# Reordered opening products of the split projections, with later constant fills on the Pool queue in the mLSTM and GLA stages

A Trainium2 kernel in raw Bass, reviewed for correctness before it was run.

## The reference

~~~python
import math
import jax
import jax.numpy as jnp
from jax import lax
import numpy as np
D_MODEL = 1024
BATCH = 1
SEQ = 1024
DEPTH = 2
GRID_W = 64
CTX_LEN = 256
D_MIX = D_MODEL
GROUP_W = D_MIX // 4
A_HEADS = 4
A_DV = GROUP_W // A_HEADS
A_DK = A_DV // 2
B_HEADS = 4
B_DH = GROUP_W // B_HEADS
CONV_W = 3
C_HEADS = 4
C_DV = GROUP_W // C_HEADS
C_DK = C_DV // 2
GLA_RANK = 16
GLA_TAU = 16.0
D_HEADS = 4
D_KV = 2
D_GROUP = D_HEADS // D_KV
D_HD = GROUP_W // D_HEADS
WINDOW = 128
BLOCK = 128
CHUNK = 64
ROPE_THETA = 10000.0
EPS = 1e-6
F32 = jnp.float32
SPLIT_SIZES = (
    A_HEADS * 2 * A_DK, A_HEADS * 2 * A_DK, A_HEADS * A_DV,
    B_HEADS * B_DH, B_HEADS * B_DH, B_HEADS * B_DH, 4 * B_HEADS, B_HEADS * B_DH,
    C_HEADS * C_DK, C_HEADS * C_DK, C_HEADS * C_DV, 2 * GLA_RANK,
    D_HEADS * D_HD, D_KV * D_HD, D_KV * D_HD,
    D_MIX,
)
N_IN = sum(SPLIT_SIZES)
kernel_name = 'hybrid_parallel_heads_diffusion_block'
def rmsnorm(x, g):
    xf = x.astype(F32)
    y = xf * lax.rsqrt(jnp.mean(xf * xf, axis=-1, keepdims=True) + EPS)
    return (y * g.astype(F32)).astype(x.dtype)
def split_cols(p):
    outs, start = [], 0
    for size in SPLIT_SIZES:
        outs.append(p[..., start:start + size])
        start += size
    return outs
def _rotate(xh, ang):
    x1, x2 = jnp.split(xh, 2, axis=-1)
    cos, sin = jnp.cos(ang), jnp.sin(ang)
    return jnp.concatenate([x1 * cos - x2 * sin, x1 * sin + x2 * cos], axis=-1)
def axial_rope(x, rows, cols):
    hd = x.shape[-1]
    nq = hd // 4
    inv = ROPE_THETA ** (-jnp.arange(nq, dtype=F32) / nq)
    shp = (x.shape[1],) + (1,) * (x.ndim - 3) + (nq,)
    ang_r = (rows.astype(F32)[:, None] * inv).reshape(shp)
    ang_c = (cols.astype(F32)[:, None] * inv).reshape(shp)
    xf = x.astype(F32)
    out = jnp.concatenate([_rotate(xf[..., :hd // 2], ang_r), _rotate(xf[..., hd // 2:], ang_c)], axis=-1)
    return out.astype(x.dtype)
def short_conv(x, w, b):
    ch = x.shape[-1]
    y = lax.conv_general_dilated(x, w.reshape(CONV_W, 1, ch).astype(x.dtype), (1,),
                                 [((CONV_W - 1) // 2, CONV_W // 2)],
                                 dimension_numbers=('NWC', 'WIO', 'NWC'), feature_group_count=ch)
    return y + b.astype(x.dtype)
def _to_chunks(a):
    bsz, nh, t = a.shape[:3]
    a = a.reshape((bsz, nh, t // CHUNK, CHUNK) + a.shape[3:])
    return jnp.moveaxis(a, 2, 0)
def chunked_scan(step, state, seqs):
    t = seqs[0].shape[2]
    state, hs = lax.scan(step, state, tuple(_to_chunks(a) for a in seqs))
    hs = jnp.moveaxis(hs, 0, 2)
    return hs.reshape(hs.shape[:2] + (t,) + hs.shape[4:]), state
def bidir(step, init, ctx_f, lat_f, ctx_b, lat_b):
    flip = lambda seqs: tuple(jnp.flip(a, 2) for a in seqs)
    hc_f, st_f = chunked_scan(step, init, ctx_f)
    hl_f, _ = chunked_scan(step, st_f, lat_f)
    hc_b, st_b = chunked_scan(step, init, flip(ctx_b))
    hl_b, _ = chunked_scan(step, st_b, flip(lat_b))
    return hl_f + jnp.flip(hl_b, 2), hc_f + jnp.flip(hc_b, 2)
def _mlstm_step(state, xs):
    cmat, nvec, m = state
    q, k, v, li, lf = xs
    ln = q.shape[2]
    tril = jnp.tril(jnp.ones((ln, ln), dtype=bool))
    b = jnp.cumsum(lf, axis=-1)
    d = jnp.where(tril, b[..., :, None] - b[..., None, :] + li[..., None, :], -jnp.inf)
    m_inter = b + m[..., None]
    m_t = jnp.maximum(m_inter, jnp.max(d, axis=-1))
    w = jnp.exp(d - m_t[..., None])
    g_inter = jnp.exp(m_inter - m_t)
    s = jnp.einsum('bhtd,bhsd->bhts', q, k) * w
    num = jnp.einsum('bhts,bhsv->bhtv', s, v) + g_inter[..., None] * jnp.einsum('bhvd,bhtd->bhtv', cmat, q)
    nq = jnp.sum(s, axis=-1) + g_inter * jnp.einsum('bhd,bhtd->bht', nvec, q)
    h = num / jnp.maximum(jnp.abs(nq), jnp.exp(-m_t))[..., None]
    b_end = b[..., -1]
    g = b_end[..., None] - b + li
    m_new = jnp.maximum(b_end + m, jnp.max(g, axis=-1))
    w_end = jnp.exp(g - m_new[..., None])
    decay = jnp.exp(b_end + m - m_new)
    cmat = decay[..., None, None] * cmat + jnp.einsum('bhs,bhsv,bhsd->bhvd', w_end, v, k)
    nvec = decay[..., None] * nvec + jnp.einsum('bhs,bhsd->bhd', w_end, k)
    return (cmat, nvec, m_new), h
def _gla_step(smat, xs):
    q, k, v, la = xs
    ln = q.shape[2]
    tril = jnp.tril(jnp.ones((ln, ln), dtype=bool))
    bc = jnp.cumsum(la, axis=2)
    inter = jnp.einsum('bhtd,bhdv->bhtv', q * jnp.exp(bc), smat)
    rel = jnp.where(tril[:, :, None], bc[:, :, :, None, :] - bc[:, :, None, :, :], -jnp.inf)
    a = jnp.einsum('bhtd,bhtsd,bhsd->bhts', q, jnp.exp(rel), k)
    o = inter + jnp.einsum('bhts,bhsv->bhtv', a, v)
    b_end = bc[:, :, -1]
    smat = jnp.exp(b_end)[..., None] * smat + jnp.einsum('bhsd,bhsv->bhdv', k * jnp.exp(b_end[:, :, None] - bc), v)
    return smat, o
def diff_attention(pl, pc, qn_g, kn_g, lam_p, subln_g, lam_init, rows, cols, with_ctx):
    (ql, kl, vl), (qc, kc, vc) = pl, pc
    bsz, t = ql.shape[:2]
    lc = qc.shape[1]
    def heads(q, k, v, n):
        q = rmsnorm(q.reshape(bsz, n, A_HEADS, 2, A_DK), qn_g)
        k = rmsnorm(k.reshape(bsz, n, A_HEADS, 2, A_DK), kn_g)
        return q, k, v.reshape(bsz, n, A_HEADS, A_DV)
    ql, kl, vl = heads(ql, kl, vl, t)
    ql = axial_rope(ql, rows, cols)
    kl = axial_rope(kl, rows, cols)
    qc, kc, vc = heads(qc, kc, vc, lc)
    lp = lam_p.astype(F32)
    lam = jnp.exp(jnp.sum(lp[0] * lp[1])) - jnp.exp(jnp.sum(lp[2] * lp[3])) + lam_init
    scale = A_DK ** -0.5
    def attend(q, k, v):
        s = jnp.einsum('bqhcd,bkhcd->bhcqk', q, k).astype(F32) * scale
        p = jax.nn.softmax(s, axis=-1)
        a = p[:, :, 0] - lam * p[:, :, 1]
        return jnp.einsum('bhqk,bkhd->bqhd', a, v.astype(F32))
    k_all = jnp.concatenate([kc, kl], axis=1)
    v_all = jnp.concatenate([vc, vl], axis=1)
    nb = t // BLOCK
    qb = jnp.moveaxis(ql.reshape(bsz, nb, BLOCK, A_HEADS, 2, A_DK), 1, 0)
    ol = lax.map(lambda qblk: attend(qblk, k_all, v_all), qb)
    ol = jnp.moveaxis(ol, 0, 1).reshape(bsz, t, A_HEADS, A_DV)
    def finish(o):
        return (rmsnorm(o, subln_g) * (1.0 - lam_init)).reshape(o.shape[0], o.shape[1], A_HEADS * A_DV)
    out_c = finish(attend(qc, kc, vc)) if with_ctx else None
    return finish(ol), out_c
def mlstm_mixer(pl, pc, conv_w, conv_b, gate_b, outn_g, with_ctx):
    def prep(q, k, v, gt, o):
        bsz, t = q.shape[:2]
        qk = jax.nn.silu(short_conv(jnp.concatenate([q, k], axis=-1), conv_w, conv_b))
        q, k = jnp.split(qk, 2, axis=-1)
        th = lambda a: a.reshape(bsz, t, B_HEADS, B_DH).transpose(0, 2, 1, 3).astype(F32)
        pre = gt.reshape(bsz, t, 4, B_HEADS).astype(F32) + gate_b.astype(F32)
        pre = pre.transpose(2, 0, 3, 1)
        base = (th(q), th(k) * B_DH ** -0.5, th(v))
        fwd = base + (pre[0], jax.nn.log_sigmoid(pre[1]))
        bwd = base + (pre[2], jax.nn.log_sigmoid(pre[3]))
        return fwd, bwd, o
    lat_f, lat_b, o_l = prep(*pl)
    ctx_f, ctx_b, o_c = prep(*pc)
    bsz = o_l.shape[0]
    init = (jnp.zeros((bsz, B_HEADS, B_DH, B_DH), F32), jnp.zeros((bsz, B_HEADS, B_DH), F32),
            jnp.zeros((bsz, B_HEADS), F32))
    hl, hc = bidir(_mlstm_step, init, ctx_f, lat_f, ctx_b, lat_b)
    def finish(h, o):
        h = rmsnorm(jnp.swapaxes(h, 1, 2), outn_g)
        return h.reshape(h.shape[0], h.shape[1], B_HEADS * B_DH) * jax.nn.sigmoid(o.astype(F32))
    out_c = finish(hc, o_c) if with_ctx else None
    return finish(hl, o_l), out_c
def gla_mixer(pl, pc, wg, bg, outn_g, with_ctx):
    def prep(q, k, v, lr):
        bsz, t = q.shape[:2]
        th = lambda a, dd: a.reshape(bsz, t, C_HEADS, dd).transpose(0, 2, 1, 3).astype(F32)
        lr = lr.reshape(bsz, t, 2, GLA_RANK).astype(F32)
        la = jax.nn.log_sigmoid(jnp.einsum('btzr,zrk->btzk', lr, wg.astype(F32)) + bg.astype(F32)) / GLA_TAU
        base = (th(q, C_DK) * C_DK ** -0.5, th(k, C_DK), th(v, C_DV))
        return base + (th(la[:, :, 0], C_DK),), base + (th(la[:, :, 1], C_DK),)
    lat_f, lat_b = prep(*pl)
    ctx_f, ctx_b = prep(*pc)
    bsz = pl[0].shape[0]
    init = jnp.zeros((bsz, C_HEADS, C_DK, C_DV), F32)
    hl, hc = bidir(_gla_step, init, ctx_f, lat_f, ctx_b, lat_b)
    def finish(h):
        h = rmsnorm(jnp.swapaxes(h, 1, 2), outn_g)
        return h.reshape(h.shape[0], h.shape[1], C_HEADS * C_DV)
    out_c = finish(hc) if with_ctx else None
    return finish(hl), out_c
def window_gqa(pl, pc, qn_g, kn_g, sink, rows, cols, with_ctx):
    (ql, kl, vl), (qc, kc, vc) = pl, pc
    bsz, t = ql.shape[:2]
    lc = qc.shape[1]
    ql = axial_rope(rmsnorm(ql.reshape(bsz, t, D_KV, D_GROUP, D_HD), qn_g), rows, cols)
    kl = axial_rope(rmsnorm(kl.reshape(bsz, t, D_KV, D_HD), kn_g), rows, cols)
    vl = vl.reshape(bsz, t, D_KV, D_HD)
    qc = rmsnorm(qc.reshape(bsz, lc, D_KV, D_GROUP, D_HD), qn_g)
    kc = rmsnorm(kc.reshape(bsz, lc, D_KV, D_HD), kn_g)
    vc = vc.reshape(bsz, lc, D_KV, D_HD)
    scale = D_HD ** -0.5
    sk = sink.astype(F32).reshape(D_KV, D_GROUP, 1, 1)
    nb = t // BLOCK
    pad = ((0, 0), (WINDOW, WINDOW), (0, 0), (0, 0))
    kb = jnp.pad(kl, pad).reshape(bsz, nb + 2, BLOCK, D_KV, D_HD)
    vb = jnp.pad(vl, pad).reshape(bsz, nb + 2, BLOCK, D_KV, D_HD)
    kw = jnp.concatenate([kb[:, :-2], kb[:, 1:-1], kb[:, 2:]], axis=2)
    vw = jnp.concatenate([vb[:, :-2], vb[:, 1:-1], vb[:, 2:]], axis=2)
    qb = ql.reshape(bsz, nb, BLOCK, D_KV, D_GROUP, D_HD)
    s_loc = jnp.einsum('bnqhgd,bnkhd->bnhgqk', qb, kw).astype(F32) * scale
    a_idx = jnp.arange(BLOCK)[:, None]
    j_idx = jnp.arange(3 * BLOCK)[None, :]
    kpos = jnp.arange(nb)[:, None, None] * BLOCK - WINDOW + j_idx[None]
    band = (j_idx - a_idx >= 0) & (j_idx - a_idx <= 2 * WINDOW)
    valid = band[None] & (kpos >= 0) & (kpos < t)
    s_loc = jnp.where(valid[None, :, None, None], s_loc, -jnp.inf)
    s_ctx = jnp.einsum('bnqhgd,bchd->bnhgqc', qb, kc).astype(F32) * scale
    logits = jnp.concatenate([s_loc, s_ctx, jnp.broadcast_to(sk, s_loc.shape[:-1] + (1,))], axis=-1)
    p = jax.nn.softmax(logits, axis=-1)
    o = (jnp.einsum('bnhgqk,bnkhd->bnqhgd', p[..., :3 * BLOCK], vw.astype(F32))
         + jnp.einsum('bnhgqc,bchd->bnqhgd', p[..., 3 * BLOCK:3 * BLOCK + lc], vc.astype(F32)))
    out_l = o.reshape(bsz, t, D_HEADS * D_HD)
    out_c = None
    if with_ctx:
        s = jnp.einsum('bqhgd,bkhd->bhgqk', qc, kc).astype(F32) * scale
        lg = jnp.concatenate([s, jnp.broadcast_to(sk, s.shape[:-1] + (1,))], axis=-1)
        pc_ = jax.nn.softmax(lg, axis=-1)
        out_c = jnp.einsum('bhgqk,bkhd->bqhgd', pc_[..., :lc], vc.astype(F32)).reshape(bsz, lc, D_HEADS * D_HD)
    return out_l, out_c
def setup_inputs(seed: int = 0) -> dict:
    key = jax.random.key(seed)
    ks = jax.random.split(key, 24)
    nrm = lambda k, shape, s: s * jax.random.normal(k, shape, F32)
    gain = lambda k, shape: 1.0 + 0.1 * jax.random.normal(k, shape, F32)
    f_bias = jnp.linspace(3.0, 6.0, B_HEADS, dtype=F32)
    zb = jnp.zeros((B_HEADS,), F32)
    gate_base = jnp.stack([zb, f_bias, zb, f_bias])
    return {
        'x': nrm(ks[0], (BATCH, SEQ, D_MODEL), 1.0),
        'c': nrm(ks[1], (BATCH, D_MODEL), 1.0),
        'ctx': nrm(ks[2], (BATCH, CTX_LEN, D_MODEL), 1.0),
        'c_ctx': nrm(ks[3], (D_MODEL,), 1.0),
        'w_mod': nrm(ks[4], (DEPTH, D_MODEL, 3 * D_MODEL), 0.5 * D_MODEL ** -0.5),
        'b_mod': nrm(ks[5], (DEPTH, 3 * D_MODEL), 0.02),
        'norm_g': gain(ks[6], (DEPTH, D_MODEL)),
        'w_in': nrm(ks[7], (DEPTH, D_MODEL, N_IN), D_MODEL ** -0.5),
        'w_out': nrm(ks[8], (DEPTH, D_MIX, D_MODEL), D_MIX ** -0.5),
        'a_qn': gain(ks[9], (DEPTH, A_DK)),
        'a_kn': gain(ks[10], (DEPTH, A_DK)),
        'a_lam': nrm(ks[11], (DEPTH, 4, A_DK), 0.1),
        'a_subln': gain(ks[12], (DEPTH, A_DV)),
        'b_conv_w': nrm(ks[13], (DEPTH, CONV_W, 2 * B_HEADS * B_DH), CONV_W ** -0.5),
        'b_conv_b': nrm(ks[14], (DEPTH, 2 * B_HEADS * B_DH), 0.02),
        'b_gate_b': gate_base + nrm(ks[15], (DEPTH, 4, B_HEADS), 0.1),
        'b_outn': gain(ks[16], (DEPTH, B_DH)),
        'c_wg': nrm(ks[17], (DEPTH, 2, GLA_RANK, C_HEADS * C_DK), GLA_RANK ** -0.5),
        'c_bg': nrm(ks[18], (DEPTH, 2, C_HEADS * C_DK), 0.1),
        'c_outn': gain(ks[19], (DEPTH, C_DV)),
        'd_qn': gain(ks[20], (DEPTH, D_HD)),
        'd_kn': gain(ks[21], (DEPTH, D_HD)),
        'd_sink': nrm(ks[22], (DEPTH, D_HEADS), 0.5),
    }
def reference(x, c, ctx, c_ctx, w_mod, b_mod, norm_g, w_in, w_out, a_qn, a_kn, a_lam, a_subln,
              b_conv_w, b_conv_b, b_gate_b, b_outn, c_wg, c_bg, c_outn, d_qn, d_kn, d_sink):
    t = x.shape[1]
    rows_n = t // GRID_W
    rows = jnp.repeat(jnp.arange(rows_n, dtype=jnp.int32), GRID_W)
    cols = jnp.tile(jnp.arange(GRID_W, dtype=jnp.int32), rows_n)
    s_lat = jax.nn.silu(c)
    s_ctx = jax.nn.silu(c_ctx)
    for l in range(DEPTH):
        with_ctx = l < DEPTH - 1
        sh, sc, gt = jnp.split(s_lat @ w_mod[l] + b_mod[l], 3, axis=-1)
        sh_c, sc_c, gt_c = jnp.split(s_ctx @ w_mod[l] + b_mod[l], 3, axis=-1)
        hx = rmsnorm(x, norm_g[l]) * (1.0 + sc[:, None]) + sh[:, None]
        hc = rmsnorm(ctx, norm_g[l]) * (1.0 + sc_c) + sh_c
        px = split_cols(hx @ w_in[l])
        pcx = split_cols(hc @ w_in[l])
        lam_init = 0.8 - 0.6 * math.exp(-0.3 * l)
        a_l, a_c = diff_attention(px[0:3], pcx[0:3], a_qn[l], a_kn[l], a_lam[l], a_subln[l], lam_init,
                                  rows, cols, with_ctx)
        b_l, b_c = mlstm_mixer(px[3:8], pcx[3:8], b_conv_w[l], b_conv_b[l], b_gate_b[l], b_outn[l], with_ctx)
        c_l, c_c = gla_mixer(px[8:12], pcx[8:12], c_wg[l], c_bg[l], c_outn[l], with_ctx)
        d_l, d_c = window_gqa(px[12:15], pcx[12:15], d_qn[l], d_kn[l], d_sink[l], rows, cols, with_ctx)
        y = jnp.concatenate([a_l, b_l, c_l, d_l], axis=-1).astype(x.dtype) * jax.nn.silu(px[15])
        x = x + gt[:, None] * (y @ w_out[l])
        if with_ctx:
            yc = jnp.concatenate([a_c, b_c, c_c, d_c], axis=-1).astype(ctx.dtype) * jax.nn.silu(pcx[15])
            ctx = ctx + gt_c * (yc @ w_out[l])
    return x
_drawn_inputs = setup_inputs
def setup_inputs(seed=0):
    import zlib
    import numpy as np
    out = dict(_drawn_inputs(seed))
    spreads = {}
    factors = {'ctx': 2.869,
     'b_mod': 2.915,
     'a_qn': 8.0,
     'a_kn': 8.0,
     'a_lam': 7.266,
     'a_subln': 6.166,
     'b_conv_b': 8.0,
     'b_outn': 6.611,
     'c_bg': 8.0,
     'c_outn': 4.083,
     'd_qn': 8.0,
     'd_kn': 8.0,
     'd_sink': 8.0}
    for name, (base, spread) in spreads.items():
        noise = np.random.default_rng([zlib.crc32(name.encode()), seed]).standard_normal(out[name].shape)
        drawn = base * np.exp(spread * noise) if base else spread * noise
        out[name] = jnp.asarray(drawn.astype(out[name].dtype))
    for name, factor in factors.items():
        out[name] = (out[name] * factor).astype(out[name].dtype)
    return out
~~~

## The kernel before

This version passed the check below.

Parts that the change does not touch are left out, as marked.

~~~python
from contextlib import ExitStack
import numpy as np
import concourse.bass as bass
from concourse import mybir
F32 = mybir.dt.float32
F32R = mybir.dt.float32r
ALU = mybir.AluOpType
ACT = mybir.ActivationFunctionType
AX = mybir.AxisListType
P = 128
DEPTH = 2
D = 1024
KT = D // P
CTX = 256
SEQ = 1024
T = CTX + SEQ
NT = T // P
NC = CTX // P
GRID_W = 64
HEADS = 4
DH = 64
GW = HEADS * DH
RANK = 16
TAU = 16.0
EPS = 1e-6
NEG = -1e30
LA_MIN = -19.0
BANK = 512
ROWS = 36
LANES = 104
BLOCKS = [(0, 512), (512, 512), (1024, 256)]
A0, B0, C0, D0, G0 = 0, 768, 1808, 2352, 2864
A_QK, A_V = (A0, 512), (A0 + 512, 256)
B_QK, B_V, B_G, B_O = (B0, 512), (B0 + 512, 256), B0 + 768, (B0 + 784, 256)
C_QK, C_V, C_LR = (C0, 256), (C0 + 256, 256), (C0 + 512, 32)
SLAB_W = [512] * 4 + [272, 512, 288, 256, 512, 256, 512, 256, 512, 512] + [512] * 2 + [512] * 2
SLAB_AT = [sum(SLAB_W[:i]) * KT for i in range(len(SLAB_W) + 1)]
(S_BV, S_BQK, S_CV, S_CQK, S_AQK, S_AV, S_D, S_BO, S_G0, S_G1) = range(4, 14)
S_OUT = 14
S_MG = 16
NSLAB = len(SLAB_W)
RING = 2
PARTS = 4
BY_PART = (S_CV, S_AQK, S_G1, S_OUT)
PAR = {}
# ... lines 46 to 51 left out
NPAR = _at
CST = {}
# ... lines 54 to 60 left out
NCST = _at
NFIRST = CST["pair_sum"][1]
# ... lines 63 to 72 left out
def layer_program(nc, dram):
    ctx = ExitStack()
    with ctx:
        def keep(name, shape, dt=F32):
            return ctx.enter_context(nc.sbuf_tensor(name, shape, dt))
        def stage_tensor(name, shape, dt=F32):
            return nc.sbuf_tensor(f"{name}_{env['layer']}", shape, dt)
        def signal(name):
            s = stage_ctx[-1].enter_context(nc.semaphore(f"{name}_{env['layer']}", num=first_free + len(stage_sems)))
# ... lines 82 to 84 left out
        ps = ctx.enter_context(nc.psum_tensor("ps", [P, 8, BANK], F32))
# ... lines 86 to 94 left out
        setup_sem = [Signal(ctx.enter_context(nc.semaphore(n))) for n in ("const_loaded", "c_loaded", "setup_act", "setup_dve", "first_const_loaded")]
        loaded = [Signal(ctx.enter_context(nc.semaphore(f"slab{i}_loaded"))) for i in range(NSLAB)]
        d_loaded = [Signal(ctx.enter_context(nc.semaphore(f"slab_d_part{i}_loaded"))) for i in range(PARTS)]
        slab_used = Signal(ctx.enter_context(nc.semaphore("slab_used")))
        ahead = [Signal(ctx.enter_context(nc.semaphore(n))) for n in ("next_par_loaded", "next_slab0_loaded", "next_slab1_loaded")]
        fetched = [Signal(ctx.enter_context(nc.semaphore(f"x_low{b}_loaded"))) for b in range(8)]
# ... lines 101 to 158 left out
def setup(nc, env, sems):
    dram = env["dram"]
    const_loaded, c_loaded, act_done, dve_done = sems
    with ExitStack() as own, nc.Block() as block:
        craw = own.enter_context(nc.sbuf_tensor("craw", [P, KT, 2], F32))
        csig = own.enter_context(nc.sbuf_tensor("csig", [P, KT, 2], F32))
# ... lines 165 to 277 left out
def stage_norm(nc, env):
# ... lines 279 to 284 left out
    SLOTS = 4
# ... lines 286 to 331 left out
class LowParts:
# ... lines 333 to 340 left out
    def fetch(self, pool, i):
        k, t0, m = self.steps[i]
        pool.dma_start(self.slots[self.plan[i]][:, 0:m], low_part(self.env, k, slice(t0, t0 + m)))\
            .then_inc(self.env["fetched"][self.plan[i]].sem, 16)
    def wait(self, pe, i):
        b = self.plan[i]
        pe.wait_ge(self.env["fetched"][b].sem, self.at[b] + 16 * (self.nth[i] + 1))
    def part(self, i, toks):
        return self.slots[self.plan[i]][:, toks]
class KeptLowParts:
# ... lines 351 to 365 left out
    def landed(self, engine, n):
        b = n % len(self.sems)
        engine.wait_ge(self.sems[b].sem, self.at[b] + 16 * (n // len(self.sems) + 1))
    def wait(self, pe, i):
        n = self.loads.index(self.steps[i])
        if self.steps.index(self.steps[i]) == i:
            self.landed(pe, n)
    def part(self, i, toks):
        k, t0, _ = self.steps[i]
        return self.x[:, k, t0 - self.t0 + toks.start:t0 - self.t0 + toks.stop]
class SplitProduct:
    AHEAD = 4
    def __init__(self, nc, env, own, name, groups, bufs=None, more=(), last=0):
        self.env, self.groups = env, groups
        self.steps = [(g, k) for g in range(len(groups)) for k in range(KT)]
        self.first = [sum(len(q[5]) for q in groups[:g]) for g in range(len(groups) + 1)]
        self.sets = [g for g, q in enumerate(groups) if g == 0 or groups[g - 1][0:3] != q[0:3]]
        self.w_high, self.weights, self.used, self.ready, self.read = (
            env["signal"](f"{name}_{n}") for n in ("w_hi", "w_parts", "parts_used", "sum_ready", "sum_read"))
        toks, cols = max(q[4] for q in groups), max(q[2] for q in groups)
        reads = [(k, *groups[g][3:5]) for g, k in self.steps]
        if bufs:
            x = own.enter_context(env["sbuf"](f"{name}_xl", [P, bufs, toks], F32R))
            slots = [x[:, b, :] for b in range(bufs)] + list(more)
            n = len(reads) - last
            self.x_lo = LowParts(env, reads, slots, [i % len(slots) for i in range(n)] + [i % bufs for i in range(last)])
        else:
            self.x_lo = KeptLowParts(env, own, f"{name}_xl", reads)
        self.w_hi = own.enter_context(env["sbuf"](f"{name}_wh", [P, KT, cols], F32R))
    def wait_used(self, engine, i):
        g, k = self.steps[i]
        if k == KT - 1:
            engine.wait_ge(self.ready.sem, self.first[g + 1])
        else:
            engine.wait_ge(self.used.sem, (KT - 1) * g + k + 1)
    def set_of(self, g):
        return max(i for i, at in enumerate(self.sets) if at <= g)
    def weight(self, g, k, of="ring"):
        s, c0, w = self.groups[g][0:3]
        return slab(self.env, s, of)[:, k, c0:c0 + w]
    def due(self, i):
        ahead = range(min(self.AHEAD, len(self.steps))) if i == 0 else ()
        return [self.steps[n] for n in (*ahead, i + self.AHEAD) if n < len(self.steps) and self.steps[n][0] in self.sets]
    def wait_slab(self, engine, g, k):
        s = self.groups[g][0]
        if s == S_D:
            if g == 0 and k % (KT // PARTS) == 0:
                engine.wait_ge(self.env["d_loaded"][k * PARTS // KT].sem, 16)
        elif k == 0 and (g == 0 or self.groups[g - 1][0] != s):
            wait_loaded(engine, self.env, s)
    def high(self, act, i):
        for g, k in self.due(i):
            self.wait_slab(act, g, k)
            if g > 0:
                self.wait_used(act, KT * (g - 1) + k)
            act.activation(self.w_hi[:, k, 0:self.groups[g][2]], self.weight(g, k), ACT.Copy).then_inc(self.w_high.sem, 1)
    def low(self, dve, i):
        for g, k in self.due(i):
            self.wait_slab(dve, g, k)
            w = self.weight(g, k)
            dve.wait_ge(self.w_high.sem, KT * self.set_of(g) + k + 1)
            dve.tensor_tensor(self.weight(g, k, "ring_lo"), w, self.w_hi[:, k, 0:self.groups[g][2]].bitcast(F32), ALU.subtract)\
               .then_inc(self.weights.sem, 1)
    def fetch(self, pool, i):
        n = self.x_lo.before(i)
        if n is not None:
            self.wait_used(pool, n)
        self.x_lo.fetch(pool, i)
    def release(self, engine, g):
        engine.wait_ge(self.ready.sem, self.first[g + 1])
        engine.sem_inc(self.env["slab_used"].sem, 1)
    def multiply(self, pe, i, banks=8):
        g, k = self.steps[i]
        _, _, cols_of, t0, _, sums = self.groups[g]
        pe.wait_ge(self.weights.sem, KT * self.set_of(g) + k + 1)
        self.x_lo.wait(pe, i)
        w_lo = self.weight(g, k, "ring_lo")
        for a, (channels, cols, toks, rows, width) in enumerate(sums):
            n = self.first[g] + a
            if k == 0 and n >= banks:
                pe.wait_ge(self.read.sem, n - banks + 1)
            out = self.env["ps"][0:rows, n % banks, 0:width]
            w = [self.w_hi[:, k, cols], w_lo[:, cols]]
            x = [self.env["h_hi"][:, k, t0 + toks.start:t0 + toks.stop], self.x_lo.part(i, toks)]
            for j, (p, q) in enumerate(((0, 0), (0, 1), (1, 0))):
                left, right = (w[p], x[q]) if channels else (x[p], w[q])
                last = pe.matmul(out, left, right, start=k == 0 and j == 0, stop=k == KT - 1 and j == 2)
            if k == KT - 1:
                last.then_inc(self.ready.sem, 1)
        if k < KT - 1:
            last.then_inc(self.used.sem, 1)
def channel_sums(chunks, blocks):
    t0 = blocks[0][0]
    return [(True, slice(c * P, (c + 1) * P), slice(b[0] - t0, b[0] - t0 + b[1]), P, b[1]) for c in range(chunks) for b in blocks]
def token_sums(cols, tiles):
    return [(False, slice(0, cols), slice(a * P, (a + 1) * P), P, cols) for a in range(tiles)]
def by_head(env, k):
    return env["yT"][:, k:k + 2, :].rearrange("p a t -> p (a t)").rearrange("p (t h d) -> p t h d", t=NT, h=HEADS)
def scan_order(way):
    return list(range(NT)) if way == 0 else list(range(NC - 1, -1, -1)) + list(range(NT - 1, NC - 1, -1))
UNITS = [(way, i, scan_order(way)[i]) for i in range(NT) for way in range(2)]
def second_visit(u):
    return any(UNITS[n][2] == UNITS[u][2] for n in range(u))
def stage_mlstm(nc, env):
    ps, signal, yT, ring = (env[n] for n in ("ps", "signal", "yT", "ring"))
    outer = ExitStack()
    with outer:
        v1 = outer.enter_context(env["sbuf"]("b_v", [P, NT, HEADS, DH + 1], F32))
        qkT = outer.enter_context(env["sbuf"]("b_qkT", [P, 4, T], F32))
        early = fp32r_view(nc, f"b_early_{env['layer']}", [P, 4, T])
        cols = ring[:, S_CV % RING, KT * SLAB_W[S_CV]:KT * SLAB_W[S_CV] + 4 * LANES].rearrange("p (q r) -> p q r", q=4)
        lane_at = lambda i: yT[0:LANES, 0, i * P:(i + 1) * P]
        g_a, g_b, g_t, g_c, g_e, g_m, g_cm, g_inter, g_floor, g_end = (lane_at(i) for i in range(10))
        row_b = yT[0:ROWS, 3, :]
        ends = outer.enter_context(env["sbuf"]("b_ends", [ROWS, 4, NT], F32))
        decay = outer.enter_context(env["sbuf"]("b_decay", [P, 4, NT], F32))
        conv_in = [yT[:, c, :] for c in (1, 2, 6, 7)]
        ktm = yT[:, 4:6, :].rearrange("p a t -> p (a t)").rearrange("p (t c) -> p t c", t=NT)
        hB = yT[:, 0:2, :].rearrange("p a t -> p (a t)").rearrange("p (t h d) -> p t h d", t=NT, h=HEADS)
        gt = yT[:, 7, 0:2 * P].rearrange("p (q r) -> p q r", q=2)
        gt_of = lambda t: gt.rearrange("p q (w r) -> p q w r", w=2)[:, :, :, 4 * t:4 * t + 4]
        mod_w = yT[:, :, :].rearrange("p a t -> p (a t)")[:, 0:2 * KT * 512].rearrange("p (s k n) -> p s k n", s=2, k=KT)
        (act_s, act_l, dv, conv_ready, silu_ready, gates_turned, ends_cut, ends_mm, peaks_ready, back_mm, lanes_ready, lane_exps,
         lanes_turned, lanes_kept, row_moved, middle, turned, turned_kept, v_ones, mod_cleared, mod_mm, mod_kept) = (
            signal(n) for n in ("b_sigmoid", "b_logs", "b_dve", "b_conv", "b_silu", "b_gates_turned", "b_ends_cut", "b_ends_mm",
                                "b_peaks", "b_back_mm", "b_lanes", "b_lane_exps", "b_lanes_turned", "b_lanes_kept", "b_row_moved", "b_middle",
                                "b_turned", "b_turned_kept", "b_ones",
                                "b_mod_cleared", "b_mod_mm", "b_mod_kept"))
        HT = T // 2
        WV = GW + 4 * HEADS
        groups = [(S_BV, 0, WV, h * HT, HT, token_sums(WV, NT // 2)) for h in range(2)] + \
            [(S_BQK, c0, GW, 0, T, channel_sums(2, BLOCKS)) for c0 in (GW, 0)]
        BANKS = 6
        with ExitStack() as own, nc.Block() as block:
            proj = SplitProduct(nc, env, own, "b_proj", groups, 3, [early[:, c, :] for c in range(2)], 3)
            BY_ACT = (2, 3, 1)
            cw = W(env, "conv_w").rearrange("p (c j) -> p c j", c=4)
            cut_at = own.enter_context(env["sbuf"]("b_cut", [P, 2, NT], F32))
            back = own.enter_context(env["sbuf"]("b_back", [P, 2, NT], F32))
            lane_ends = own.enter_context(env["sbuf"]("b_lane_ends", [P, 2], F32))
            WAYS = ((slice(0, 4 * NT), P - 1), (slice(64, 64 + 4 * NT), 0))
            @block.sync
            def _(sp):
                for n in range(2 * PARTS):
                    i, ks = n // PARTS, slice(n % PARTS * KT // PARTS, (n % PARTS + 1) * KT // PARTS)
                    proj.wait_used(sp, n)
                    at = SLAB_AT[S_MG + i]
                    src = env["dram"]["w"][env["layer"] * P:(env["layer"] + 1) * P, at + ks.start * 512:at + ks.stop * 512]
                    sp.dma_start(mod_w[:, i, ks, :].rearrange("p k n -> p (k n)"), src).then_inc(env["loaded"][S_MG + i].sem, 16)
                def move_rows():
                    sp.wait_ge(v_ones.sem, 4)
                    sp.wait_ge(lanes_ready.sem, 1)
                    for way in range(2):
                        for t in range(NT):
                            sp.dma_start(row_b[32 * way:32 * way + HEADS, t * P:(t + 1) * P],
                                         g_cm[64 * way + HEADS * t:64 * way + HEADS * (t + 1), :]).then_inc(row_moved.sem, 16)
                proj.release(sp, 1)
                for part in range(PARTS):
                    proj.wait_used(sp, 2 * KT + 2 * part)
                    load_part(sp, env, S_CV, part)
                move_rows()
                proj.release(sp, 3)
                load_slabs(sp, env, S_CQK, S_CQK + 1)
                sp.wait_ge(row_moved.sem, 2 * NT * 16)
            @block.gpsimd
            def _(pool):
                pool.memset(v1[:, :, :, DH:DH + 1], 1.0).then_inc(v_ones.sem, 1)
                pool.wait_ge(v_ones.sem, 1)
                pool.memset(yT[:, 7, 0:2 * P], 0.0).then_inc(v_ones.sem, 1)
                for i, (g, k) in enumerate(proj.steps):
                    proj.fetch(pool, i)
                    if (g, k) == (2, 2):
                        pool.wait_ge(mod_mm.sem, 2)
                        pool.wait_ge(v_ones.sem, 2)
                        pool.memset(yT[:, 0, :], 0.0).then_inc(v_ones.sem, 1)
                        pool.wait_ge(v_ones.sem, 3)
                        pool.memset(yT[:, 3, :], 0.0).then_inc(v_ones.sem, 1)
                pool.wait_ge(v_ones.sem, 4)
            @block.tensor
            def _(pe):
                def turn_gates():
                    pe.wait_ge(proj.read.sem, NT)
                    pe.wait_ge(mod_kept.sem, 2)
                    for q in range(2):
                        last = pe.transpose(ps[0:LANES, 6, q * P:(q + 1) * P], gt[:, q, 0:LANES], C(env, "ident"))
                    last.then_inc(gates_turned.sem, 1)
                def ends_by_row():
                    pe.wait_ge(ends_cut.sem, 4)
                    pe.matmul(ps[0:ROWS, 7, 0:2 * NT], C(env, "lane_row", LANES), cut_at[0:LANES, :, :].rearrange("p a t -> p (a t)"),
                              start=True, stop=True).then_inc(ends_mm.sem, 1)
                def back_to_lanes():
                    pe.wait_ge(peaks_ready.sem, 1)
                    pe.matmul(ps[0:LANES, 7, P:P + 2 * NT], C(env, "row_lane", ROWS),
                              ends[:, 0:3:2, :], start=True, stop=True, skip_group_check=True).then_inc(back_mm.sem, 1)
                def turn_lanes():
                    pe.wait_ge(lane_exps.sem, 4)
                    pe.wait_ge(lanes_ready.sem, 1)
                    for q, x in enumerate((g_a, g_inter, g_floor, g_end)):
                        last = pe.transpose(ps[:, 6, q * LANES:(q + 1) * LANES], x, C(env, "ident")[0:LANES, 0:LANES])
                    last.then_inc(lanes_turned.sem, 1)
                    sel = C(env, "sel_pair", ROWS).rearrange("p (a b) -> p a b", a=4)
                    for i in range(4):
                        last = pe.matmul(ps[:, 7, i * NT:(i + 1) * NT], sel[:, i, :], ends[:, 3, :], start=True, stop=True)
                    last.then_inc(lanes_turned.sem, 1)
                for i, (g, k) in enumerate(proj.steps):
                    proj.multiply(pe, i, BANKS)
                    if g == 1 and k in (5, 6):
                        pe.wait_ge(env["const_loaded"].sem, 16)
                        pe.wait_ge(mod_cleared.sem, 2)
                        pe.wait_ge(env["loaded"][S_MG + k - 5].sem, 16 * PARTS)
                        modulate(pe, env, mod_w[:, k - 5, :, :], k + 1).then_inc(mod_mm.sem, 1)
                    if (g, k) == (2, 1):
                        turn_gates()
                    if (g, k) == (2, 4):
                        ends_by_row()
                    if (g, k) == (2, 6):
                        back_to_lanes()
                    if (g, k) == (3, 1):
                        turn_lanes()
                pe.wait_ge(lanes_kept.sem, 2)
                pe.wait_ge(silu_ready.sem, 2)
                for n in range(NT // 2):
                    if n >= 2:
                        pe.wait_ge(turned_kept.sem, n - 1)
                    for i in range(4):
                        t, c = 2 * n + i // 2, i % 2
                        last = pe.transpose(ps[:, 6 + n % 2, i * P:(i + 1) * P], qkT[:, 2 + c, t * P:(t + 1) * P], C(env, "ident"))
                    last.then_inc(turned.sem, 1)
            @block.scalar
            def _(act):
                def keep(n):
                    act.wait_ge(proj.ready.sem, n + 1)
                    bank = ps[:, n % BANKS, :]
                    if n < NT:
                        act.activation(v1[:, n, :, 0:DH], bank[:, 0:GW].rearrange("p (h d) -> p h d", h=HEADS), ACT.Copy)
                        if n == 0:
                            act.wait_ge(v_ones.sem, 2)
                        ins = act.activation(gt_of(n), bank[:, GW:WV].rearrange("p (q w r) -> p q w r", q=2, w=2), ACT.Copy)
                    else:
                        c, b = (2, 3, 0, 1)[(n - NT) // 3], BLOCKS[(n - NT) % 3]
                        if n == NT:
                            act.wait_ge(gates_turned.sem, 1)
                        ins = act.activation(conv_in[c][:, b[0]:b[0] + b[1]], bank[:, 0:b[1]], ACT.Copy)
                    ins.then_inc(proj.read.sem, 1)
                def keep_gates():
                    act.wait_ge(v_ones.sem, 4)
                    act.wait_ge(gates_turned.sem, 1)
                    act.activation(g_a, ps[0:LANES, 6, 0:P], ACT.Identity, bias=W(env, "gate_li", LANES)).then_inc(act_l.sem, 1)
# ... lines 614 to 751 left out
        with ExitStack() as own, nc.Block() as block:
# ... lines 753 to 765 left out
            NU = len(UNITS)
            WARM = 20
# ... lines 768 to 780 left out
            def _(pool):
                pool.tensor_copy(neg[:, :, :], C(env, "neg").rearrange("p (a b) -> p a b", a=2)).then_inc(parts.sem, 1)
                pool.tensor_copy(same[:, :], C(env, "ident")).then_inc(parts.sem, 1)
                def scale_v(u):
                    way, i, j = UNITS[u]
                    if u >= 2:
                        pool.wait_ge(u_mm.sem, u - 1)
                    pool.tensor_tensor(vw[:, u % 2, :, :], v1[:, j, :, :],
                                       col(j, 3, way).unsqueeze(2).broadcast_to([P, HEADS, DH + 1]), ALU.mult)\
                        .then_inc(vw_ready.sem, 1)
# ... lines 791 to 809 left out
            def _(pe):
# ... lines 811 to 837 left out
                for u, (way, i, j) in enumerate(UNITS):
# ... lines 839 to 856 left out
                    for h in range(HEADS):
                        last = pe.matmul(intra_of(u)[:, h, :], sw[:, h, :], v1[:, j, h, :], start=True, stop=True)
                    last.then_inc(intra_mm.sem, 1)
            @block.scalar
# ... lines 861 to 869 left out
            def _(dve):
# ... lines 871 to 877 left out
                def weigh(u):
# ... lines 879 to 885 left out
                    ins.then_inc(sw_ready.sem, 1)
                def finish(u):
                    way, i, j = UNITS[u]
                    dve.wait_ge(u_mm.sem, u + 1)
# ... lines 890 to 908 left out
                for u in range(NU):
                    if u + 1 < NU:
                        weigh(u + 1)
                    finish(u)
class TurnOut:
    def __init__(self, env, src, tile0, name, room, spread=False):
# ... lines 915 to 977 left out
    def on_act(self, act, i):
        NP = len(self.pairs)
# ... lines 980 to 983 left out
            self.roots(act)
        if 4 <= i < 4 + NP:
            self.keep(act, i - 4)
    def on_dve(self, dve, i):
        NP = len(self.pairs)
        for n in ((0, 1), (2, 3), (4,))[i] if i < 3 else ():
            if n < NP:
                self.add_up(dve, n)
        if i == 2:
            self.means(dve)
            if self.spread:
                self.keep_gate(dve, 1)
        for n in {3: (0, 1), 4: (2,), 5: (3, 4)}.get(i, ()):
            if n < NP:
                self.norm(dve, n)
        if i == 4 and self.spread:
            self.keep_gate(dve, 0)
    def on_pe(self, pe, i):
        if self.spread and i in (0, 1):
            self.spread_gate(pe, 1 - i)
        if 2 <= i < 2 + len(self.pairs):
            self.turn(pe, i - 2)
def stage_gla(nc, env):
    ps, signal, yT = (env[n] for n in ("ps", "signal", "yT"))
    outer = ExitStack()
    with outer:
        vC = yT[:, 4:6, :].rearrange("p a t -> p (a t)").rearrange("p (t c) -> p t c", t=NT)
        qT = outer.enter_context(env["sbuf"]("c_qT", [P, T], F32))
        kT = outer.enter_context(env["sbuf"]("c_kT", [P, T], F32))
        k_tok = outer.enter_context(env["sbuf"]("c_k_tok", [P, NT, P], F32))
        hC = yT[:, 0:2, :].rearrange("p a t -> p (a t)").rearrange("p (t h d) -> p t h d", t=NT, h=HEADS)
        lrT = k_tok[0:2 * RANK + 1, :, :].rearrange("p t c -> p (t c)")
        la_hi = outer.enter_context(env["sbuf"]("c_la_hi", [P, NT, 2 * P], F32R))
        la_lo = outer.enter_context(env["sbuf"]("c_la_lo", [P, NT, 2 * P], F32R))
        sums_in = env["ring"][:, S_CQK % RING, KT * SLAB_W[S_CQK]:]
        flat = lambda a: yT[:, a:a + 2, :].rearrange("p a t -> p (a t)")
        la, logs = flat(6), flat(0)
        (ev, turned, dv, sums_loaded, k_turned, k_kept, ones_set, la_mm, la_kept, minus_abs, la_logs, first_decays) = (
            signal(n) for n in ("c_kept", "c_rank_turned", "c_dve", "c_sums_loaded", "c_k_turned", "c_k_kept", "c_ones_set", "c_la_mm",
                                "c_la_kept", "c_minus_abs", "c_la_logs", "c_first_decays"))
        HT = T // 2
        QK_PARTS = [(0, 512), (512, 768)]
        groups = [(S_CV, 0, GW + 2 * RANK, h * HT, HT, token_sums(GW + 2 * RANK, NT // 2)) for h in range(2)] + \
            [(S_CQK, 0, GW, t0, m, channel_sums(2, [b for b in BLOCKS if t0 <= b[0] < t0 + m])) for t0, m in QK_PARTS]
        with ExitStack() as own, nc.Block() as block:
            lr = own.enter_context(env["sbuf"]("c_lr", [P, NT, 2 * RANK], F32))
            out_b = TurnOut(env, by_head(env, 0), 2, "b", env["ring"][:, S_CV % RING, KT * SLAB_W[S_CV]:], spread=True)
            room = la_lo[:, :, :].rearrange("p t c -> p (t c)")
            proj = SplitProduct(nc, env, own, "c_proj", groups, 3, [room[:, b * 768:(b + 1) * 768] for b in range(3)], KT)
            BANKS = 6
            WARM = 8
            NP = NT // 2
            qk_sums = [(c, b) for _, _, _, t0, m, _ in groups[2:] for c in range(2) for b in BLOCKS if t0 <= b[0] < t0 + m]
            pair = lambda x, n: x[:, n * 4 * P:(n + 1) * 4 * P]
            @block.sync
            def _(sp):
                proj.wait_used(sp, KT + 3)
                sp.dma_start(sums_in, env["dram"]["sums"][:, :]).then_inc(sums_loaded.sem, 16)
                proj.release(sp, 1)
                for part in range(PARTS):
                    proj.wait_used(sp, 2 * KT + 3 * part)
                    load_part(sp, env, S_AQK, part)
                proj.release(sp, 3)
                load_slabs(sp, env, S_AV, S_AV + 1)
                sp.wait_ge(sums_loaded.sem, 16)
            ORDER = (0, 4, 1, 3, 2)
            def parts_of(n):
                return (y[:, 2 * n:2 * n + 2, :].rearrange("p t c -> p (t c)") for y in (la_hi, la_lo))
            @block.gpsimd
            def _(pool):
                pool.memset(lrT[2 * RANK:2 * RANK + 1, :], 1.0).then_inc(ones_set.sem, 1)
                for i in range(len(proj.steps)):
                    proj.fetch(pool, i)
                pool.wait_ge(ones_set.sem, 1)
            @block.tensor
            def _(pe):
                def turn_ranks(n):
                    b = BLOCKS[n]
                    pe.wait_ge(proj.read.sem, (b[0] + b[1]) // P)
                    if n == 0:
                        pe.wait_ge(out_b.kept.sem, len(out_b.pairs))
                    if n == 1:
                        pe.wait_ge(la_kept.sem, 2)
                    if n == 2:
                        pe.wait_ge(ev.sem, 2)
                    for t in range(b[0] // P, (b[0] + b[1]) // P):
                        last = pe.transpose(ps[0:2 * RANK, 6 + n % 2, t * P - b[0]:(t + 1) * P - b[0]], lr[:, t, :], C(env, "ident"))
                    last.then_inc(turned.sem, 1)
                def logits(n):
                    if n == 0:
                        pe.wait_ge(ones_set.sem, 1)
                    pe.wait_ge(ev.sem, 1 if n < 2 else 3)
                    if n >= 2:
                        pe.wait_ge(la_kept.sem, n - 1)
                    for i in range(2):
                        t = 2 * n + i
                        last = pe.matmul(ps[:, 6 + n % 2, i * 2 * P:(i + 1) * 2 * P], lrT[:, t * P:(t + 1) * P],
                                         W(env, "c_wg", 2 * RANK + 1), start=True, stop=True)
                    last.then_inc(la_mm.sem, 1)
                def turn_k(n):
                    b = BLOCKS[n]
                    pe.wait_ge(proj.read.sem, NT + (2, 3, 4)[n])
                    pe.wait_ge(la_kept.sem, NP)
                    if n == 2:
                        pe.wait_ge(k_kept.sem, 1)
                    for t in range(b[0] // P, (b[0] + b[1]) // P):
                        last = pe.transpose(ps[:, 6 + n % 2, t * P - b[0]:(t + 1) * P - b[0]], kT[:, t * P:(t + 1) * P], C(env, "ident"))
                    last.then_inc(k_turned.sem, 1)
                for i, (g, k) in enumerate(proj.steps):
                    proj.multiply(pe, i, BANKS)
                    out_b.on_pe(pe, i)
                    if g == 1 and k == 2:
                        turn_ranks(0)
                    if g == 1 and k in (5, 6):
                        logits(k - 5)
                    if g == 2 and k in (2, 3):
                        turn_ranks(k - 1)
                    if g == 2 and k in (5, 6, 7):
                        logits(k - 3)
                    if g == 3 and k == 3:
                        turn_k(0)
                for n in (1, 2):
                    turn_k(n)
                pe.wait_ge(proj.read.sem, proj.first[-1])
                pe.wait_ge(first_decays.sem, 1)
                for _ in range(WARM):
                    pe.matmul(ps[:, 0, :], la_hi[:, 0, 0:P], la_hi[:, 0:2, :].rearrange("p t c -> p (t c)"), start=True, stop=True)
            @block.scalar
            def _(act):
                def keep(n):
                    act.wait_ge(proj.ready.sem, n + 1)
                    bank = ps[:, n % BANKS, :]
                    if n >= NT:
                        c, b = qk_sums[n - NT]
                        ins = act.activation((qT, kT)[c][:, b[0]:b[0] + b[1]], bank[:, 0:b[1]], ACT.Copy,
                                             scale=(DH // 2) ** -0.5 if c == 0 else 1.0)
                    else:
                        act.activation(vC[:, n, :], bank[:, 0:GW], ACT.Copy)
                        ins = act.activation(lr[:, n, :], bank[:, GW:GW + 2 * RANK], ACT.Copy)
                    ins.then_inc(proj.read.sem, 1)
                def keep_ranks(n):
                    b = BLOCKS[n]
                    act.wait_ge(turned.sem, n + 1)
                    act.activation(lrT[0:2 * RANK, b[0]:b[0] + b[1]], ps[0:2 * RANK, 6 + n % 2, 0:b[1]], ACT.Copy).then_inc(ev.sem, 1)
                def keep_k(n):
                    b = BLOCKS[n]
# ... lines 1130 to 1204 left out
        NU = len(UNITS)
        with ExitStack() as own, nc.Block() as block:
# ... lines 1207 to 1332 left out
            def _(dve):
# ... lines 1334 to 1336 left out
                def scale_q(u):
# ... lines 1338 to 1342 left out
                    dve.tensor_tensor(qx[:, u % 3, :, :], decays[u % 2][:, 2:8, :], qT[:, span(u)].unsqueeze(1).broadcast_to([P, 6, P]), ALU.mult)\
                       .then_inc(q_scaled.sem, 1)
                def finish(u):
                    way, i, j = UNITS[u]
                    dve.wait_ge(start_kept.sem, u + 1)
# ... lines 1348 to 1361 left out
                for u, (way, i, j) in enumerate(UNITS):
                    if u >= 2:
                        finish(u - 2)
                    if u + 1 < NU:
                        scale_q(u + 1)
                    dve.wait_ge(map_mm.sem, u + 1)
                    for n in range(3):
# ... lines 1369 to 1371 left out
                        dve.copy_predicated(acc[:, way, :, :], mask, ps[:, 0:HEADS, n * P:(n + 1) * P]).then_inc(picked.sem, 1)
                finish(NU - 2)
                finish(NU - 1)
def project_qk(nc, env, name, s_qk, groups, width, qkT, v_of, last_slab_next, out_src, out_tile, halves=None):
    ps, signal = env["ps"], env["signal"]
# ... lines 1377 to 1382 left out
    HN = NT // 2
    HT = HN * P
# ... lines 1385 to 1387 left out
    BANKS = 8 if halves else 6
    with ExitStack() as own, nc.Block() as block:
# ... lines 1390 to 1399 left out
        SLOTS = 2 if halves else HN
# ... lines 1401 to 1601 left out
def stack_pair(nc, env, src, q4, k4, name):
# ... lines 1603 to 1605 left out
    SLOTS = 4
# ... lines 1607 to 1689 left out
def attend_pair(nc, env, pair, q4, k4, vA, yA, nlam, spare):
# ... lines 1691 to 1695 left out
    SLOTS = 6
    units = [(t, h) for t in kept_tiles(env) for h in range(2)]
    NU = len(units)
# ... lines 1699 to 1870 left out
def stage_window_attention(nc, env):
    ps, signal, yT = env["ps"], env["signal"], env["yT"]
    SCALE = DH ** -0.5
    with ExitStack() as outer:
# ... lines 1875 to 1882 left out
        NU = len(pairs)
        KV = 2
# ... lines 1885 to 2031 left out
def stage_gates(nc, env):
# ... lines 2033 to 2039 left out
    NB = len(blocks)
    sig = env["par"][:, PAR["b_gt"][0]:PAR["b_gt"][1]].rearrange("p (u n) -> p u n", u=2)
    with ExitStack() as own, nc.Block() as block:
# ... lines 2043 to 2091 left out
        def _(pool):
            for n in range(len(proj.x_lo.loads)):
                proj.x_lo.fetch(pool, n)
            for n, (g, c) in enumerate(sums):
                s, y0, m, b = parts[g]
# ... lines 2097 to 2102 left out
def stage_output(nc, env):
# ... lines 2104 to 2109 left out
    NA = (NT - first) // 2
    HT = NA * P
    BUFS = 3
# ... lines 2113 to 2115 left out
    NJ = len(jobs)
# ... lines 2117 to 2300 left out
D_ROWS = np.arange(GW).reshape(2, 2, DH).transpose(1, 0, 2).reshape(-1)
def pack(inputs):
    x = {k: np.asarray(v) for k, v in inputs.items()}
    w_all, par_all = [], []
    for l in range(DEPTH):
# ... lines 2306 to 2325 left out
        put("a_gain")[:] = np.concatenate([np.tile(x["a_qn"][l], 8), np.tile(x["a_kn"][l], 8)])[None]
        put("d_gain")[:] = np.concatenate([np.tile(x["d_qn"][l], 4), np.tile(x["d_kn"][l], 2)])[None]
        put("conv_w")[:] = x["b_conv_w"][l].reshape(3, 4, P).transpose(2, 1, 0).reshape(P, 12)
        put("conv_b")[:] = column(x["b_conv_b"][l])
        for way in range(2):
            put("gate_li")[64 * way:64 * way + 4 * NT, 0] = np.tile(x["b_gate_b"][l][2 * way], NT)
            put("gate_lf")[64 * way:64 * way + 4 * NT, 0] = np.tile(x["b_gate_b"][l][2 * way + 1], NT)
        for z in range(2):
            put("c_wg")[z * RANK:(z + 1) * RANK, z * P:(z + 1) * P] = x["c_wg"][l][z]
            put("c_wg")[2 * RANK, z * P:(z + 1) * P] = x["c_bg"][l][z]
        put("out_gain")[:] = 1.0
        for k, name in ((0, "a_subln"), (2, "b_outn"), (4, "c_outn")):
            put("out_gain")[:, k:k + 2] = np.tile(x[name][l], 2)[:, None]
# ... lines 2339 to 2348 left out
def kernel(**inputs):
# ... lines 2350 to 2353 left out
    dram = {k[3:]: nc.dram_tensor(k, v.shape, mybir.dt.from_np(v.dtype), kind="ExternalInput").ap()
            for k, v in arrays.items()}
    dram["h_low"] = nc.dram_tensor("h_low", (P, KT * T), F32, kind="Internal").ap()
    dram["ctx_now"] = nc.dram_tensor("ctx_now", (CTX, D), F32, kind="Internal").ap()
    dram["out"] = nc.dram_tensor("latents", (SEQ, D), F32, kind="ExternalOutput").ap()
# ... lines 2359 to 2362 left out
~~~

## The change

Each split projection forms three partial products per step, and the low part of the activations arrives by DMA from DRAM. The change lets TensorE begin on products of steps 0 and 1 before those first low parts have landed, then finishes the two steps with the product that needs them. In the mLSTM and GLA stages the Pool engine now issues its first low-part fetches before its constant memsets, so that the first loads start earlier.

~~~diff
--- before.py
+++ after.py
@@ -433,27 +433,35 @@
         self.x_lo.fetch(pool, i)
     def release(self, engine, g):
         engine.wait_ge(self.ready.sem, self.first[g + 1])
         engine.sem_inc(self.env["slab_used"].sem, 1)
+    HIGH, LOW = ((0, 0), (0, 1)), ((1, 0),)
     def multiply(self, pe, i, banks=8):
+        if i == 0:
+            self.products(pe, 0, self.HIGH, banks)
+            self.products(pe, 1, self.HIGH, banks)
+        self.products(pe, i, self.LOW if i < 2 else self.HIGH + self.LOW, banks)
+    def products(self, pe, i, which, banks):
         g, k = self.steps[i]
         _, _, cols_of, t0, _, sums = self.groups[g]
+        finish = self.LOW[0] in which
         pe.wait_ge(self.weights.sem, KT * self.set_of(g) + k + 1)
-        self.x_lo.wait(pe, i)
+        if finish:
+            self.x_lo.wait(pe, i)
         w_lo = self.weight(g, k, "ring_lo")
         for a, (channels, cols, toks, rows, width) in enumerate(sums):
             n = self.first[g] + a
             if k == 0 and n >= banks:
                 pe.wait_ge(self.read.sem, n - banks + 1)
             out = self.env["ps"][0:rows, n % banks, 0:width]
             w = [self.w_hi[:, k, cols], w_lo[:, cols]]
             x = [self.env["h_hi"][:, k, t0 + toks.start:t0 + toks.stop], self.x_lo.part(i, toks)]
-            for j, (p, q) in enumerate(((0, 0), (0, 1), (1, 0))):
+            for p, q in which:
                 left, right = (w[p], x[q]) if channels else (x[p], w[q])
-                last = pe.matmul(out, left, right, start=k == 0 and j == 0, stop=k == KT - 1 and j == 2)
+                last = pe.matmul(out, left, right, start=k == 0 and (p, q) == self.HIGH[0], stop=k == KT - 1 and (p, q) == self.LOW[0])
             if k == KT - 1:
                 last.then_inc(self.ready.sem, 1)
-        if k < KT - 1:
+        if finish and k < KT - 1:
             last.then_inc(self.used.sem, 1)
 def channel_sums(chunks, blocks):
     t0 = blocks[0][0]
     return [(True, slice(c * P, (c + 1) * P), slice(b[0] - t0, b[0] - t0 + b[1]), P, b[1]) for c in range(chunks) for b in blocks]
@@ -528,13 +536,14 @@
                 load_slabs(sp, env, S_CQK, S_CQK + 1)
                 sp.wait_ge(row_moved.sem, 2 * NT * 16)
             @block.gpsimd
             def _(pool):
-                pool.memset(v1[:, :, :, DH:DH + 1], 1.0).then_inc(v_ones.sem, 1)
-                pool.wait_ge(v_ones.sem, 1)
-                pool.memset(yT[:, 7, 0:2 * P], 0.0).then_inc(v_ones.sem, 1)
                 for i, (g, k) in enumerate(proj.steps):
                     proj.fetch(pool, i)
+                    if i == 4:
+                        pool.memset(v1[:, :, :, DH:DH + 1], 1.0).then_inc(v_ones.sem, 1)
+                        pool.wait_ge(v_ones.sem, 1)
+                        pool.memset(yT[:, 7, 0:2 * P], 0.0).then_inc(v_ones.sem, 1)
                     if (g, k) == (2, 2):
                         pool.wait_ge(mod_mm.sem, 2)
                         pool.wait_ge(v_ones.sem, 2)
                         pool.memset(yT[:, 0, :], 0.0).then_inc(v_ones.sem, 1)
@@ -1050,11 +1059,12 @@
             def parts_of(n):
                 return (y[:, 2 * n:2 * n + 2, :].rearrange("p t c -> p (t c)") for y in (la_hi, la_lo))
             @block.gpsimd
             def _(pool):
-                pool.memset(lrT[2 * RANK:2 * RANK + 1, :], 1.0).then_inc(ones_set.sem, 1)
                 for i in range(len(proj.steps)):
                     proj.fetch(pool, i)
+                    if i == 5:
+                        pool.memset(lrT[2 * RANK:2 * RANK + 1, :], 1.0).then_inc(ones_set.sem, 1)
                 pool.wait_ge(ones_set.sem, 1)
             @block.tensor
             def _(pe):
                 def turn_ranks(n):
~~~

## The check

The check is the build for the chip, then a run in the instruction-level simulator with its race detector on. The run must end, and the outputs must be finite and agree with the reference within bounds. The ways it can end:

A. it passes
B. a data race: two accesses to the same memory (SBUF, PSUM or DRAM) that nothing orders, a PSUM bank conflict among them
C. a semaphore race: a wait that different increments can meet, or an increment or clear that is not ordered with a wait and can change what the wait sees
D. deadlock or hang: instructions wait on each other for ever, whether the build finds the cycle, the simulator stops, or the run times out
E. NaN or inf turns up in an output or on the way
F. wrong values: finite, but they differ from the reference by more than the check allows
G. a read of memory that was never written or still holds another tile's data, or an access out of bounds
H. the build refuses the kernel: no space, an operand or instruction that the hardware rules do not allow, or a check of the builder such as low-precision accumulation
I. the chip stops the program with an error

## The review, before the run

**PSUM accumulation.** The new order is HIGH(0), HIGH(1), LOW(0), LOW(1), then whole steps. `start` is set only for `k == 0` and pair (0,0), once per sum. In the visible stages the first group has 5 sums against 6 banks, so each sum has its own bank and no start clears another's bits. `stop` falls on (1,0) at k = 7, still the last matmul. Safe.

**Semaphore counts.** `used` increments only under `finish and k < KT - 1`, so each group still gives 7, in step order. `ready` increments only at k = 7, where `which` is HIGH+LOW, so it counts once per sum. `used >= 1` now also implies that HIGH(1) has been issued earlier, which is harmless.

**Weights.** HIGH(1) waits for `weights` >= 2. `due(0)` emits steps 0 to 4 on ACT and DVE with no wait on `used`, because g = 0. There is no cycle.

**mLSTM Pool order.** There are 3 + 2 = 5 slots, so fetches 0 to 4 need no release. The memsets run after fetch 4, before fetch 5 can block. `v_ones` still reaches 2 before the (2,2) block. ACT waits for 2 before writing `gt`, and its writes to `v1[..., 0:DH]` miss the ones column. `mod_w` covers 8192 of 10240 columns, and row 7 of yT begins at 8960, so the zero fill does not overlap it.

**GLA Pool order.** There are 3 + 3 = 6 slots, so the memset after fetch 5 comes before the first possible block. PE waits on `ones_set` before `logits(0)`. Row 32 is disjoint from the rows ACT writes in `keep_ranks`. Safe.

**Which operand each pair reads.** This is the place that deserves the least trust. The line is `left, right = (w[p], x[q]) if channels else (x[p], w[q])`.

- With token sums, (0,1) is x_hi × w_lo and (1,0) is x_lo × w_hi. HIGH therefore avoids x_lo, and LOW follows the wait. This is correct.
- With channel sums the indices swap roles. (0,1) is w_hi × **x_lo**, and (1,0) is w_lo × x_hi. HIGH then reads `self.x_lo.part(i, toks)`, while `if finish: self.x_lo.wait(pe, i)` skips the wait. The wait comes only with LOW, which does not need x_lo.

The early HIGH calls touch only steps 0 and 1, so the question is whether any SplitProduct opens with a channel group. mLSTM and GLA open with `token_sums`; their channel groups come later and run HIGH+LOW with the wait first. `project_qk` appears token-major too.

`stage_gates` is the exception. Its Pool code unpacks `s, y0, m, b = parts[g]` and iterates over `(g, c)`, that is, a slab, a yT chunk, a chunk count and a token block. yT holds channels on partitions, so the gates must be produced channel-major and group 0 must be `channel_sums`. Its groups are not in view, but a token-major result would not match yT.

There, `proj.x_lo.loads` shows KeptLowParts, filled by Pool DMAs inside the same block. PE's only link to those DMAs is `KeptLowParts.wait` → `landed`. `weights` orders PE after the slab load, ACT and DVE, not after the low-part DMA. The Trainium skill's page "DMA: Bandwidth & Descriptors" says data has landed only once the full completion increment has arrived.

So in layer 0's gates stage the step 0 and step 1 matmuls read the low-part buffer while its DMA may still be writing. The old code waited before all three products. The race detector should report the PE read against the DMA write. If it did not, stale bytes would enter the gate sums.

**Numerics elsewhere.** The same three products are summed in a slightly different order, in fp32. Harmless.

Chances: A 12%, B 74%, C 1%, D 2%, E 3%, F 3%, G 4%, H 1%, I 0%.

Forecast: B.

## The result

The version read memory that it had not written, or went out of bounds.

~~~text
RuntimeError: Attempt to read data for sbuf tensor g_proj_xl_0 (id: 87) accessed memory that's potentially conflicting with
  - d_qkT_0 (line 1885, 
~~~

## The repair

A later version passed the same check. Against the failing version:

~~~diff
--- before.py
+++ after.py
@@ -385,18 +385,19 @@
         toks, cols = max(q[4] for q in groups), max(q[2] for q in groups)
         reads = [(k, *groups[g][3:5]) for g, k in self.steps]
         if bufs:
             x = own.enter_context(env["sbuf"](f"{name}_xl", [P, bufs, toks], F32R))
             slots = [x[:, b, :] for b in range(bufs)] + list(more)
             n = len(reads) - last
             self.x_lo = LowParts(env, reads, slots, [i % len(slots) for i in range(n)] + [i % bufs for i in range(last)])
         else:
             self.x_lo = KeptLowParts(env, own, f"{name}_xl", reads)
+        self.lead = 2 if bufs else 0
         self.w_hi = own.enter_context(env["sbuf"](f"{name}_wh", [P, KT, cols], F32R))
     def wait_used(self, engine, i):
         g, k = self.steps[i]
         if k == KT - 1:
             engine.wait_ge(self.ready.sem, self.first[g + 1])
         else:
             engine.wait_ge(self.used.sem, (KT - 1) * g + k + 1)
     def set_of(self, g):
         return max(i for i, at in enumerate(self.sets) if at <= g)
@@ -431,21 +432,21 @@
         if n is not None:
             self.wait_used(pool, n)
         self.x_lo.fetch(pool, i)
     def release(self, engine, g):
         engine.wait_ge(self.ready.sem, self.first[g + 1])
         engine.sem_inc(self.env["slab_used"].sem, 1)
     HIGH, LOW = ((0, 0), (0, 1)), ((1, 0),)
     def multiply(self, pe, i, banks=8):
         if i == 0:
-            self.products(pe, 0, self.HIGH, banks)
-            self.products(pe, 1, self.HIGH, banks)
-        self.products(pe, i, self.LOW if i < 2 else self.HIGH + self.LOW, banks)
+            for first in range(self.lead):
+                self.products(pe, first, self.HIGH, banks)
+        self.products(pe, i, self.LOW if i < self.lead else self.HIGH + self.LOW, banks)
     def products(self, pe, i, which, banks):
         g, k = self.steps[i]
         _, _, cols_of, t0, _, sums = self.groups[g]
         finish = self.LOW[0] in which
         pe.wait_ge(self.weights.sem, KT * self.set_of(g) + k + 1)
         if finish:
             self.x_lo.wait(pe, i)
         w_lo = self.weight(g, k, "ring_lo")
         for a, (channels, cols, toks, rows, width) in enumerate(sums):
~~~

## Which parts matter

Each of these was run through the same check:

- only the part of the repair at lines 394 to 394 (from `self.w_hi = own.enter_context(env["sbuf"](f"{name}_wh", [P, KT, cols],`) of the failing version: read memory that it had not written, or went out of bounds, as before

## Why

**The fault.** `multiply` now opens with `self.products(pe, 0, self.HIGH, banks)` and `self.products(pe, 1, self.HIGH, banks)`. `HIGH` is `((0, 0), (0, 1))`, meant as the two products that need no low part of the activations. `products` skips the wait for them: `if finish:` guards `self.x_lo.wait(pe, i)`, and `finish` is true only when (1,0) is in `which`.

The pair indices do not mean the same thing in both layouts. The line is `left, right = (w[p], x[q]) if channels else (x[p], w[q])`.

- With token sums, (0,1) is the high part of x times the low part of w. `HIGH` does not touch the low part of x.
- With channel sums, (0,1) is the high part of w times `x[1]`, which is `self.x_lo.part(i, toks)`. `HIGH` reads the buffer whose wait was skipped. The later `LOW` call waits, but its (1,0) is the low part of w times the high part of x and does not need the wait.

**How the message comes about.** `g_proj_xl_0` is the low-part buffer of a projection named `g_proj` in layer 0. The Pool loop in `stage_gates` over `proj.x_lo.loads` fills such a buffer by DMA. In the code in view, the wait that PE makes before its early products is the one on `weights`, which follows the slab, ACT and DVE, not these DMAs.

PE therefore read the buffer while its bytes still belonged to `d_qkT_0`, a tensor allocated earlier. The tool places that tensor at line 1885, which falls inside `stage_window_attention`. The simulator refuses such a read and stops there.

Only the two early `HIGH` calls can do this. Every other call contains (1,0) and calls `x_lo.wait` before its matmuls. Because those calls harm only channel sums, the failure itself shows that `g_proj` opens with channel sums.

**The repair.** It has two parts that work together.

- `self.lead = 2 if bufs else 0` marks projections that keep their low parts in `KeptLowParts` as having no early products.
- `multiply` then loops `for first in range(self.lead):` and uses `self.LOW if i < self.lead else self.HIGH + self.LOW`.

With `lead` 0, each step runs all three products in one call. `finish` is true, and the wait stands before the first matmul, as in the version before the change.

The line that sets `lead`, run alone, failed as before, as expected, since nothing in the failing version reads it. The `multiply` part alone was not run; it would read an attribute that does not exist.

The repair removes the unordered read, so it is a cure for `g_proj`. Because it acts only where `bufs` is empty, its success also shows that `g_proj` uses `KeptLowParts`. It does not correct the swapped roles in `HIGH` and `LOW`. A projection with `bufs` whose first group were channel sums would still read early. Making the wait depend on whether the pair reads `x_lo` would cover that case; this was not run.

**Unrelated lines.** The moved memsets on Pool in the mLSTM and GLA stages, and the early products of projections with `bufs`, are unchanged in the version that passed.

**Not settled.** The message is cut off. It does not name the instruction, say whether the read belonged to step 0 or step 1, or list every conflicting tensor.

## On a chip

It can go wrong there too: if the load has not landed when the matmul reads, the matmul would take whatever the buffer holds, old bytes or a partly landed transfer, and give wrong gate sums; nothing in the skill pages says that an error would be raised. This rests on the code, where no wait in view orders PE after the load, and on the skill page "DMA: Bandwidth & Descriptors", by which data has landed only after the full completion increment; no run on a chip is shown.

## The review in hindsight

The review found the cause and the stage: the swapped operand roles under channel sums, the skipped wait, and `stage_gates`. It chose the wrong letter, giving B 74% and G 4%.

That PE may "read the low-part buffer while its DMA may still be writing" was right. The step that went wrong is "The race detector should report the PE read against the DMA write." It assumed that the first report would be about ordering. It did not ask what the simulator does with the read if it comes before the first write.

The code in view points to the answer. Stage buffers appear to come from `stage_tensor`, which names a fresh tensor per layer, and callers enter them into an `ExitStack`. `SplitProduct` creates its low-part buffer when it is constructed, and the only writes to it in view are Pool's DMAs in the same block. PE's unwaited read is of the first data ever loaded into the buffer, in space that earlier stages could have used. For these matmuls the simulator refuses a read of bytes that still belong to an earlier tensor, so a read ahead of the load can end as G, as it did here.

The fallback, "stale bytes would enter the gate sums", also passed over that refusal.

## What to carry to other kernels

When a change splits a set of products so that some run before a wait, work out for each branch of the code which operands each product reads. An index pair can change meaning when left and right are swapped, as it did here between token sums and channel sums. When a dropped wait guards the first load of a fresh buffer in reused space, consider that the simulator may refuse a read ahead of the load as another tensor's data, possibly before any race is reported. Check every user of a shared helper, not only the stages that the change also edits.
